# A change to a kernel

A Trainium2 kernel in raw Bass. Each change is traced through the code before it is run; then its result is given, and at the end why.

## The inputs

From the reference program:

~~~python
D_MODEL = 1024
BATCH = 1
SEQ = 2048
DEPTH = 1
D_MIX = D_MODEL
D_LRU = D_MIX // 2
D_HY = D_MIX - D_LRU
LRU_HEADS = 8
LRU_HEAD_DIM = D_LRU // LRU_HEADS
LRU_CONV = 4
LRU_C = 8.0
HY_ORDER = 2
HY_CONV = 3
HY_BANDS = 16
HY_EMB = 2 * HY_BANDS + 1
HY_FFN = 64
HY_FAST_DECAY_PCT = 0.3
HY_SLOW_DECAY_PCT = 1.5
HY_DECAY_TARGET = 1e-2
D_IN = 2 * D_LRU + (HY_ORDER + 1) * D_HY
N_GROUPS = 4
EXPERTS_PER_GROUP = 8
N_EXPERTS = N_GROUPS * EXPERTS_PER_GROUP
TOP_K = 2
D_EXPERT = D_MODEL // 2
MOE_BLOCK = 128
EPS = 1e-6
kernel_name = "hybrid_lru_hyena_hmoe_encoder"
~~~

The reference program's inputs, by name, type and shape:

~~~text
x: float32 [1, 2048, 1024]
norm_mix_g: float32 [1, 1024]
w_in: float32 [1, 1024, 2560]
lru_conv_w: float32 [1, 4, 512]
lru_conv_b: float32 [1, 512]
lru_wr_f: float32 [1, 8, 64, 64]
lru_br_f: float32 [1, 512]
lru_wi_f: float32 [1, 8, 64, 64]
lru_bi_f: float32 [1, 512]
lru_lambda_f: float32 [1, 512]
lru_wr_b: float32 [1, 8, 64, 64]
lru_br_b: float32 [1, 512]
lru_wi_b: float32 [1, 8, 64, 64]
lru_bi_b: float32 [1, 512]
lru_lambda_b: float32 [1, 512]
hy_conv_w: float32 [1, 3, 1536]
hy_conv_b: float32 [1, 1536]
hy_filt_w1: float32 [1, 33, 64]
hy_filt_b1: float32 [1, 64]
hy_filt_freq1: float32 [1, 64]
hy_filt_w2: float32 [1, 64, 64]
hy_filt_b2: float32 [1, 64]
hy_filt_freq2: float32 [1, 64]
hy_filt_w3: float32 [1, 64, 2048]
hy_skip: float32 [1, 2, 512]
grp_norm_lru_g: float32 [1, 512]
grp_norm_hy_g: float32 [1, 512]
w_out: float32 [1, 1024, 1024]
norm_ffn_g: float32 [1, 1024]
router_group_w: float32 [1, 1024, 4]
router_group_b: float32 [1, 4]
router_expert_w: float32 [1, 1024, 32]
router_expert_b: float32 [1, 32]
exp_w1: float32 [1, 32, 1024, 512]
exp_w3: float32 [1, 32, 1024, 512]
exp_w2: float32 [1, 32, 512, 1024]
norm_final_g: float32 [1024]
~~~

## The kernel

This version passes the check below. Parts that the changes do not touch are left out, as marked.

~~~python
import math
from contextlib import ExitStack
import numpy as np
import concourse.bass as bass
from concourse import mybir
from concourse.bass import ds
P = 128
SEQ, D = 2048, 1024
CH = 512
KC = D // P
CT = CH // P
NCHUNK = SEQ // 512
EPS = 1e-6
N = 2 * SEQ
R = 64
N1, N2 = P, N // P
HALF = N1 // 2
PAIRS = N2 // 2
NT = 16
N_GROUPS, PER_GROUP = 4, 8
N_EXP = N_GROUPS * PER_GROUP
# ... lines 22 to 31 left out
    def __init__(self, eng, sem, base=0):
        self.eng, self.sem, self.base, self.n = eng, sem, base, 0
# ... lines 34 to 70 left out
def in_place(nc, ctx, name, shape):
    offset = -(-nc.sbuf_base // 32) * 32
    low = ctx.enter_context(nc.sbuf_tensor(f"{name}_lo", shape, F32R))
    return low, nc.alloc_sbuf_tensor_at(f"{name}_raw", shape, F32, offset=offset)
def norm_and_filters(nc, dram, h_hi, h_lo, X, invn, ident, marks):
# ... lines 76 to 80 left out
    with ExitStack() as ctx:
        sb = lambda name, shape, dt=F32: ctx.enter_context(nc.sbuf_tensor(name, shape, dt))
        sem = PhaseSemaphores(nc, ctx)
        marks["w_at"] = -(-nc.sbuf_base // 32) * 32
        ka1, acc_flat = sb("ka1", [P, 2 * CH]), sb("acc", [P, 2 * CH])
        marks["w_raw_at"] = -(-nc.sbuf_base // 32) * 32
        zz = sb("zz", [P, SEQ])
        w_first = nc.alloc_sbuf_tensor_at("w_first", [P, 2, KC, P], F32, offset=marks["w_raw_at"])
# ... lines 89 to 101 left out
        skip = [dec[R * o:R * o + 1, 0, o, :] for o in range(2)]
# ... lines 103 to 122 left out
        def _(sp):
            sp.dma_start(feats, dram["feats"]).then_inc(feats_in, 16)
            for h in range(2):
                sp.dma_start(w1[:, R * h:R * h + R], dram["hy_filt_w1"].rearrange("o i j -> (o i) j")).then_inc(feats_in, 16)
            for q, name in enumerate(("hy_filt_b1", "hy_filt_freq1", "hy_filt_b2", "hy_filt_freq2")):
                for h in range(2):
                    sp.dma_start(vec[R * h:R * h + R, q:q + 1], dram[name].rearrange("o n -> n o")).then_inc(vec_in, 16)
            sp.wait_ge(w2_zero, 1)
            for h in range(2):
                sp.dma_start(w2[0:R, R * h:R * h + R], dram["hy_filt_w2"].rearrange("o i j -> (o i) j")).then_inc(w2_in, 16)
            sp.dma_start(gain[:, :], dram["norm_mix_g"].rearrange("o d -> (o d)").partition_broadcast(P)).then_inc(gain_in, 16)
            sp.dma_start(ident[:, :], dram["ident"]).then_inc(ident_in, 16)
            for h in range(2):
                src = dram["hy_filt_w3"].rearrange("o i (d r c) -> (o i) d r c", d=2, r=2)[:, h]
                sp.dma_start(w3[R * h:R * h + R, :, :], src).then_inc(f_in, 16)
# ... lines 138 to 171 left out
        def _(pe):
# ... lines 173 to 181 left out
            for i in range(NT):
# ... lines 183 to 185 left out
                for k in range(KC):
                    last = pe.transpose(pa[i % 2][:, k // 4, k % 4 * P:(k % 4 + 1) * P], X[:, i, k * P:(k + 1) * P], ident[:, :])
# ... lines 188 to 191 left out
            def generate(j):
                if j >= 2:
                    pe.wait_ge(k_ready, j - 1)
                for o in range(2):
                    for h in range(2):
                        rows, out = slice(R * h, R * h + R), slice(R * (h ^ o), R * (h ^ o) + R)
                        last = pe.matmul(pk[j % 2][out, o, :], view[rows, j], w3[rows, o, :], start=True, stop=True)
# ... lines 199 to 230 left out
        def _(act):
# ... lines 232 to 240 left out
            def root(n):
                act.wait_ge(ms_ready, n + 1)
                half = slice(n * NT // 2, (n + 1) * NT // 2)
                act.activation(rstd[:, half], rstd[:, half], ACT.Sqrt).then_inc(rstd_ready, 1)
            def turned(first, last):
                for i in range(first, last):
                    act.wait_ge(tp_ready, i + 1)
                    act.activation(X[:, i, :], pa[i % 2].rearrange("p a n -> p (a n)"), ACT.Copy).then_inc(evacuated, 1)
# ... lines 249 to 257 left out
            act.activation(zz[0:R, :], arg[0:R, :], ACT.Sin).then_inc(mlp_sin, 1)
            act.activation(zz[R:P, 1:SEQ][:, ::-1], arg[R:P, 1:SEQ], ACT.Sin).then_inc(mlp_sin, 1)
# ... lines 260 to 265 left out
            def evacuate(i):
# ... lines 267 to 269 left out
                act.activation(kst[:, i % 3], pa[i % 2][:, :, :], ACT.Copy).then_inc(kst_ready, 1)
# ... lines 271 to 273 left out
            for j in range(2, N2):
                magnitude(j)
                evacuate(j - 2)
                if j % 2 == 0 or j == N2 - 1:
                    i = min(j // 2 - 1, NT - 1) if j < N2 - 1 else NT - 1
                    act.activation(h_hi[:, i, :], X[:, i, :], ACT.Copy).then_inc(high, 1)
# ... lines 280 to 282 left out
        def _(dve):
            step = Steps(dve, steps)
            def mean_square(n):
                half = slice(n * NT // 2, (n + 1) * NT // 2)
# ... lines 287 to 310 left out
            dve.memset(zz[R:P, 0:1], 0.0)
# ... lines 312 to 329 left out
            for o in range(2):
                dve.scalar_tensor_tensor(out=skip[o], in0=pk[0][R * o:R * o + 1, o, :], scalar=EPS, in1=skip[o], op0=ALU.add, op1=ALU.mult).then_inc(norm_ready, 1)
            dve.wait_ge(norm_ready, 2)
            dve.wait_ge(abs_ready, 1)
            for o in range(2):
                first = kt0[R * o:R * o + 1, o, :]
# ... lines 336 to 343 left out
Q_CONV_W, Q_CONV_B, Q_BR, Q_BI, Q_LAM = 0, 4, (5, 7), (6, 8), (9, 10)
Q_HW, Q_HB, Q_GA, N_Q = 11, 20, 23, 25
Q_EXP = (25, 26)
def project_and_lru(nc, dram, h_hi, h_lo, invn, ident, ps, marks):
    with ExitStack() as ctx:
        sb = lambda name, shape, dt=F32: ctx.enter_context(nc.sbuf_tensor(name, shape, dt))
        sem = PhaseSemaphores(nc, ctx)
        assert marks["w_at"] == -(-nc.sbuf_base // 32) * 32
        w_hi = sb("wp_hi", [P, 2, KC, P], F32R)
        assert marks["w_raw_at"] == -(-nc.sbuf_base // 32) * 32
        w_lo, w_raw = in_place(nc, ctx, "wp", [P, 2, KC, P])
# ... lines 355 to 360 left out
        I, Q = [spread_out.rearrange("p b l g n -> p (b l g n)"), hc[:, 1, :]], tst.rearrange("p t n -> p (t n)")
# ... lines 362 to 379 left out
        after = lambda f, n=3: 4 * f + n + 1
# ... lines 381 to 392 left out
        halves = [slice(R * h, R * h + R) for h in range(2)]
        w_v = dram["w_in"].rearrange("o (k p) n -> p (o k) n", p=P)
        def at_least(eng, s, count):
            if count > 0:
                eng.wait_ge(s, count)
        marks.update(weighed=weighed, xraw=xraw, WG=WG, fs=fs, mm_done=mm_done, evac=evac, tr_evac=tr_evac, xc_ready=xc_ready, sa_out=sa_out,
                     gates_done=after(gate_place[CT - 1] + 3), projected=after(place["g", CT - 1]))
        block = yield sem
        @block.sync
        def _(sp):
# ... lines 403 to 405 left out
            def load_gates(c):
                for g, name in enumerate(gates):
                    for h in range(2):
                        src = dram[name].rearrange("o h i j -> (o h) i j")[c * 2 + h]
                        sp.dma_start(WG[R * h:R * h + R, g, R * h:R * h + R], src).then_inc(wg_in, 16)
# ... lines 411 to 413 left out
            rows = [("lru_conv_w", Q_CONV_W), ("lru_conv_b", Q_CONV_B), ("lru_br_f", 5), ("lru_bi_f", 6),
# ... lines 415 to 417 left out
            for name, q in rows:
# ... lines 419 to 458 left out
        def _(pe):
            def project(j):
                f, s = place[TILES[j]], j % 2
                pe.wait_ge(w_low, j + 1)
                for n in range(NCHUNK):
                    at_least(pe, evac, after(f - 1, n))
                    out = pj[n].rearrange("p (t q) -> p t q", q=P)
                    for k in range(KC):
                        cols = slice(k * P, k * P + P)
                        hi, lo = h_hi[:, 4 * n:4 * n + 4, cols], h_lo[:, 4 * n:4 * n + 4, cols]
                        for i, (w, h) in enumerate(((w_hi, hi), (w_hi, lo), (w_lo, hi))):
                            last = pe.matmul(out, w[:, s, k, :], h, start=(k == 0 and i == 0), stop=(k == KC - 1 and i == 2))
# ... lines 471 to 473 left out
                    if j == 0 and n == 0:
                        pe.wait_ge(par_in, 16 * 12)
                        pe.transpose(tp[0][:, 0:P], prow[:, :], ident[:, :]).then_inc(pt_t, 1)
# ... lines 477 to 484 left out
            def gate_quarters(c):
                pe.wait_ge(xc_ready, c + 1)
                pe.wait_ge(wg_in, 16 * 8 * (c + 1))
                for kind in range(2):
                    for n in range(NCHUNK):
# ... lines 490 to 492 left out
                        for d in range(2):
                            for h in range(2):
                                rows, out = halves[h], halves[h ^ d]
                                last = pe.matmul(pj[b + d][out, :], WG[rows, 2 * d + kind, R * h:R * h + R], xc[rows, n * 512:(n + 1) * 512],
                                                 start=True, stop=True)
                            last.then_inc(mm_done, 1)
            def transposes(s):
                pe.wait_ge(hc_ready, s + 1)
                v = hc[:, s % 2, :].rearrange("p (q l) -> p l q", l=NT)
                for b in range(4):
                    at_least(pe, tr_evac, group(s) + b - 3)
                    for q in range(4):
                        last = pe.transpose(tp[b][:, q * P:(q + 1) * P], v[:, 4 * b + q], ident[:, :])
                    last.then_inc(tr_done, 1)
            def spread(c, b):
                pe.wait_ge(tr_evac, c * PER_C + SPREAD + (0 if b < 2 else 2 * b - 2))
                for g in range(2):
                    h = slice(g * HALF, g * HALF + HALF)
# ... lines 511 to 528 left out
        def _(act):
            col = lambda q, c: PT[:, q, c:c + 1]
            col_of = lambda q, c, d: (PT_swapped if c and d else PT)[:, q, c:c + 1]
            def high(j):
                at_least(act, w_in[j % 2], 16 * (j // 2))
                act.activation(w_hi[:, j % 2], raw_tile(j), ACT.Copy).then_inc(w_high, 1)
            def evacuate(f, out, func=ACT.Copy, bias=None, chunks=range(NCHUNK)):
# ... lines 536 to 542 left out
            def evacuate_tile(j, out, func=ACT.Copy):
# ... lines 544 to 550 left out
            def evacuate_turned(s):
                if s % 3 != 1:
                    at_least(act, tst_out, 16 * (s // 3 * 2 + (s % 3) // 2))
                for b in range(4):
                    act.wait_ge(tr_done, group(s) + b + 1)
                    act.activation(tst[:, 4 * b:4 * b + 4, :], tp[b].rearrange("p (t n) -> p t n", n=P), ACT.Copy).then_inc(tr_evac, 1)
            def evacuate_spread(c, b):
                first = c * PER_C + SPREAD
                at_least(act, sa_out[b % 2], 32 * c + 16 * (b // 2))
                for g in range(2):
                    act.wait_ge(tr_done, first + 2 * b + g + 1)
                    act.activation(spread_out[:, b % 2, :, g, :], tp[2 * b % 4 + g].rearrange("p (t n) -> p t n", n=P), ACT.Copy).then_inc(tr_evac, 1)
# ... lines 563 to 638 left out
        def _(dve):
# ... lines 640 to 645 left out
            def low(j):
                dve.wait_ge(w_high, j + 1)
                dve.tensor_tensor(w_lo[:, j % 2], raw_tile(j), w_hi[:, j % 2].bitcast(F32), ALU.subtract).then_inc(w_low, 1)
# ... lines 649 to 679 left out
            def lru_scan(d):
                o = slice(None, None, -1) if d else slice(None)
# ... lines 682 to 687 left out
            def gate_result(c):
                by_row = lambda a: a.rearrange("p (n q) -> p n q", n=HALF)
                for n in range(NCHUNK):
                    rows = slice(n * HALF // NCHUNK, (n + 1) * HALF // NCHUNK)
                    dve.wait_ge(evac, after(place["g", c], n))
                    last = dve.tensor_tensor(Q.rearrange("p (q n) -> p n q", n=HALF)[:, rows], by_row(T[0])[:, rows], by_row(G)[:, rows], ALU.mult)
# ... lines 694 to 716 left out
            step(dve.tensor_tensor(taps, taps, invn[:, :, :].unsqueeze(1).broadcast_to([P, 3, 2, CT]), ALU.mult))
# ... lines 718 to 746 left out
def conv(nc, dram, h_at, ps, marks):
    with ExitStack() as ctx:
        sb = lambda name, shape, dt=F32: ctx.enter_context(nc.sbuf_tensor(name, shape, dt))
        sem = PhaseSemaphores(nc, ctx)
        K = 1024
        at = lambda name, shape, offset, dt=F32: nc.alloc_sbuf_tensor_at(name, shape, dt, offset=offset)
# ... lines 753 to 755 left out
        w_hi, w_lo = at("wo_hi", [P, KC, D], marks["w_at"], F32R), at("wo_lo", [P, KC, D], marks["w_at"] + 32 * K, F32R)
        w_raw = at("wo_raw", [P, KC, D], marks["w_at"] + 32 * K)
        marks["wo"] = w_hi, w_lo
# ... lines 759 to 854 left out
        def _(pe):
            def k_product(n):
# ... lines 857 to 864 left out
                for r in range(2):
                    for t in range(2):
                        h = slice(t * HALF, t * HALF + HALF)
                        last = pe.matmul(pk[n % 2][h, r, :], forward(p, t, r), kin[n % 3][:, t, :], start=True, stop=True)
                last.then_inc(k_mm, 1)
            def z_product(n):
# ... lines 871 to 874 left out
                for r in range(2):
                    for t in range(2):
                        h = slice(t * HALF, t * HALF + HALF)
                        last = pe.matmul(pz[h, r, :], forward(p, t, r), zin[n % 3][:, t, :], start=True, stop=True)
                    last.then_inc(z_mm, 1)
            def inverse(n):
# ... lines 881 to 885 left out
                for r, y, done in ((0, yr, yr_ready), (1, yi, yi_ready)):
                    pe.wait_ge(done, n + 1)
                    for t in range(2):
                        h = slice(t * HALF, t * HALF + HALF)
# ... lines 890 to 901 left out
            def collect(out, l):
# ... lines 903 to 906 left out
                for g in range(2):
                    h = slice(g * HALF, g * HALF + HALF)
                    last = pe.matmul(out[h, :], ia[:, :], stage[:, l // 2 % 3, l % 2 * 2 + g, :], start=True, stop=True)
                last.then_inc(i_mm, 1)
            def spread(bank, l):
# ... lines 912 to 915 left out
                for g in range(2):
                    h = slice(g * HALF, g * HALF + HALF)
# ... lines 918 to 932 left out
        def _(act):
            def signal(n):
                for r in range(2):
# ... lines 936 to 938 left out
                    act.activation(zs[:, n % 2, r, :], pz[:, r, :], ACT.Copy).then_inc(zs_ready, 1)
            def result(n):
# ... lines 941 to 943 left out
                act.activation(qo[:, n % 2], pq[:, :, :], ACT.Copy).then_inc(q_evac, 1)
            def high(k):
                if k % 2 == 0:
                    act.wait_ge(wo_in[k // 2], 16)
                act.activation(w_hi[:, k, :], w_raw[:, k, :], ACT.Copy, scale=gAB[:, k // 4, k % 4:k % 4 + 1]).then_inc(w_high, 1)
# ... lines 949 to 958 left out
            for l in range(NT):
# ... lines 960 to 963 left out
                act.activation(spread_out[:, c % 3, l % 2 * 2, :], (pz, *pk)[l % 3][:, 0, :], ACT.Copy).then_inc(a_act, 1)
# ... lines 965 to 978 left out
        def _(dve):
            def products(n):
                dve.wait_ge(k_mm, n + 1)
                for r, out in ((0, by_r), (1, by_i)):
# ... lines 983 to 986 left out
                    dve.tensor_tensor(out[:, n % 2], pk[n % 2][:, :, :], zs[:, n % 2, r, :].unsqueeze(1).broadcast_to([P, 2, CH]), ALU.mult).then_inc(prod, 1)
# ... lines 988 to 990 left out
                both = dve.tensor_tensor(yi[:, n % 2, :], by_r[:, n % 2, 1, :], by_i[:, n % 2, 0, :], ALU.add)
                if n % PAIRS == 0:
                    both.then_inc(y0_i, 1)
                    dve.wait_ge(y0_i, n // PAIRS + 1)
                    both = dve.tensor_copy(yi[0:1, n % 2, :], by_i[0:1, n % 2, 1, :])
                both.then_inc(yi_ready, 1)
            def low(k):
                dve.wait_ge(w_high, k + 1)
                dve.scalar_tensor_tensor(out=w_lo[:, k, :], in0=w_raw[:, k, :], scalar=gAB[:, k // 4, k % 4:k % 4 + 1], in1=w_hi[:, k, :].bitcast(F32),
# ... lines 1000 to 1029 left out
            low(KC - 1)
        yield
def transform_tables():
# ... lines 1033 to 1042 left out
        th = 2 * np.pi * np.outer(n2, j + N1 * n(N2)) / N
        B[j, 0, :, 0], B[j, 1, :, 0], B[j, 0, :, 1], B[j, 1, :, 1] = np.cos(th), np.sin(th), -np.sin(th), np.cos(th)
        Inv[j, 0, :, 0], Inv[j, 1, :, 0], Inv[j, 0, :, 1], Inv[j, 1, :, 1] = np.cos(th).T, -np.sin(th).T, np.sin(th).T, np.cos(th).T
    B[0, 0, :, 0, 0], B[0, 0, :, 1, 0] = 1, (-1.0) ** n2
    Inv[0, 0, 0, 0], Inv[0, 1, 0, 0] = 1, (-1.0) ** n2
    for s in range(1, N2):
        part, k = (0, N1 * s) if s < N2 // 2 else (1, HALF + N1 * (s - N2 // 2))
        th = 2 * np.pi * n2 * k / N
        B[0, part, :, 0, s], B[0, part, :, 1, s] = np.cos(th), -np.sin(th)
        Inv[0, 0, s, part], Inv[0, 1, s, part] = 2 * np.cos(th), -2 * np.sin(th)
    IA /= N
    fwd = B.reshape(N2, 2, 2 * N2, 2, N2)
    full = np.zeros((N2, 2, 2 * N2, 2, 2, N2))
    inv = np.zeros((PAIRS, 2, 2, N2, 2, 2, 2 * N2))
    for jj in range(2):
        full[:, jj, :, :, jj] = fwd[:, jj]
        inv[:, :, jj, :, :, jj] = Inv.reshape(PAIRS, 2, 2, 2, N2, 2 * N2)[:, :, jj].transpose(0, 1, 3, 2, 4)
    f = np.float32
    pos, t = n(SEQ, dtype=f), np.linspace(0, 1, SEQ, dtype=f)
    bands = np.linspace(1e-4, 15, 16, dtype=f)
    ang = (f(2 * math.pi / SEQ) * pos)[:, None] * bands
    feats = np.concatenate([t[:, None], np.cos(ang), np.sin(ang)], -1).T
    deltas = np.abs(np.linspace(math.log(1e-2) / 1.5, math.log(1e-2) / 0.3, CH, dtype=f))
    back = np.concatenate([np.zeros(1, f), t[1:][::-1]])
    decay = np.exp(-np.concatenate([t, back])[:, None] * deltas).reshape(N1, N2, CH)
    out = dict(fa_filter=np.stack([F, np.roll(F, HALF, 0)], 1), fa_signal=np.concatenate([F[:HALF], F[:HALF]]), inv_a=IA,
# ... lines 1069 to 1075 stand in the diff
        sem = PhaseSemaphores(nc, ctx)
# ... lines 1077 to 1083 stand in the diff
        yt = sb("yt", [P, 4, CH])
        y_hi, y_lo = sb("y_hi", [P, 2, 2, CH], F32R), sb("y_lo", [P, 2, 2, CH], F32R)
# ... lines 1086 to 1098 stand in the diff
        ia_in, par_in, ones_ready = sem("ia5_in", 0), sem("par5_in", 0), sem("ones5_ready", 0)
        i_mm, gated, z_squared, z_turned, zb_round, zb_split = (sem(n, 0) for n in ("i5_mm", "gated5", "z5_squared", "z5_turned", "zb_round", "zb_split"))
        sq_ready, sum1, sum2, ssq_mm, ya_round, ya_split = (sem(n, 0) for n in ("sq_ready", "sum1", "sum2", "ssq_mm", "ya_round", "ya_split"))
# ... lines 1102 to 1108 stand in the diff
        by_k = lambda a: a.rearrange("p (k n) -> p k n", k=4)
        block = sem.begin()
        def at_least(eng, s, count):
            if count > 0:
                eng.wait_ge(s, count)
        @block.sync
        def _(sp):
            load = lambda dst, src: sp.dma_start(dst, src).then_inc(par_in, 16)
            def load_stage(c):
                at_least(sp, i_mm, 2 * c - 4)
                sp.dma_start(stage[:, c % 3], dram["SI"][1][:, 4 * c:4 * c + 4, :]).then_inc(stage_in[c % 3], 16)
            def load_gate(b):
                at_least(sp, gated, 4 * b - 4)
                sp.dma_start(gate[:, b % 2], dram["L"][1][:, 4 * b:4 * b + 4, :]).then_inc(gate_in[b % 2], 16)
            def load_y(t):
                at_least(sp, ya_split, t - 3)
                sp.dma_start(yt[:, t % 4], dram["YT"][t].rearrange("p k n -> p (k n)")).then_inc(y_in[t % 4], 16)
            def load_x(t):
                at_least(sp, x2_ready, 2 * t - 2)
                for g in range(2):
                    sp.dma_start(xt[HALF * g:HALF * g + HALF, t % 2, :], x_t[t, g]).then_inc(x_in[t % 2], 16)
            load_stage(0)
            load_gate(0)
            sp.dma_start(ia[:, :], dram["inv_a"]).then_inc(ia_in, 16)
            load_y(0)
# ... lines 1134 to 1139 stand in the diff
            load(rb[:, N_GROUPS:NL], dram["router_expert_b"].rearrange("o d -> (o d)").partition_broadcast(P))
            load(gain[:, :], dram["norm_ffn_g"].rearrange("o d -> (o d)").partition_broadcast(P))
            load_x(1)
            load_stage(2)
            load_y(2)
            load_y(3)
            load_gate(1)
            for name, table in tables.items():
                sp.dma_start(table[:, :], dram[name]).then_inc(table_in, 16)
            for t in range(NT):
                if t % 2 == 0 and t // 2 + 3 < NT // 2:
                    load_stage(t // 2 + 3)
                if t % 4 == 3 and t // 4 + 2 < NT // 4:
                    load_gate(t // 4 + 2)
                if t + 4 < NT:
                    load_y(t + 4)
                if t + 2 < NT:
                    load_x(t + 2)
            sp.wait_ge(table_in, 16 * len(tables))
# ... lines 1159 to 1164 stand in the diff
                pool.tensor_tensor(sq[:, s, 0:256], sq[:, s, 0:256], sq[:, s, 256:512], ALU.add).then_inc(sum1, 1)
                pool.wait_ge(sum1, t + 1)
                pool.tensor_tensor(sq[:, s, 0:128], sq[:, s, 0:128], sq[:, s, 128:256], ALU.add).then_inc(sum2, 1)
        @block.tensor
        def _(pe):
            def collect(t):
                pe.wait_ge(stage_in[t // 2 % 3], 16 * (t // 6) + 16)
                at_least(pe, zb_split, t)
                for g in range(2):
                    rows = slice(g * HALF, g * HALF + HALF)
                    last = pe.matmul(pz[rows, :], ia[:, :], stage[:, t // 2 % 3, t % 2 * 2 + g, :], start=True, stop=True)
                last.then_inc(i_mm, 1)
            def turn_z(t):
                pe.wait_ge(gated, t + 1)
                for q in range(4):
                    last = pe.transpose(pz[:, q * P:(q + 1) * P], z[:, t % 2, q * P:(q + 1) * P], ident[:, :])
                last.then_inc(z_turned, 1)
            def half(t, part, banks, done):
                for c in range(2):
                    for k in range(4):
                        for i, (y, w) in enumerate(((y_hi, w_hi), (y_hi, w_lo), (y_lo, w_hi))):
                            last = pe.matmul(banks[c][:, :], y[:, t % 2, part, k * P:k * P + P], w[:, 4 * part + k, c * 512:(c + 1) * 512],
                                             start=(k == 0 and i == 0), stop=(k == 3 and i == 2))
                    last.then_inc(done, 1)
            def transposes(t):
                pe.wait_ge(h_ready, t + 1)
                at_least(pe, hT_ready, 2 * t)
                for k in range(KC):
# ... lines 1193 to 1205 stand in the diff
            turn_z(0)
# ... lines 1207 to 1223 stand in the diff
                at_least(pe, x2_ready, 2 * t)
# ... lines 1225 to 1233 stand in the diff
                s = t % 2
                act.wait_ge(y_in[t % 4], 16 * (t // 4) + 16)
                at_least(act, ssq_mm, t - 1)
                act.activation(sq[:, s, :], yt[:, t % 4, :], ACT.Square).then_inc(sq_ready, 1)
                at_least(act, projB, 2 * t - 2)
                act.activation(y_hi[:, s, 0, :], yt[:, t % 4, :], ACT.Copy).then_inc(ya_round, 1)
            def second_half(t):
                s = t % 2
                act.wait_ge(gated, t + 1)
                at_least(act, ms, t - 1)
                at_least(act, s2_ready, t - 1)
                at_least(act, z_squared, t)
                act.activation(junk[:, 0:CH], z[:, s, :], ACT.Square, accum_out=st[:, s, 8:9]).then_inc(z_squared, 1)
                act.wait_ge(z_turned, t + 1)
                act.activation(y_hi[:, s, 1, :], pz[:, :], ACT.Copy).then_inc(zb_round, 1)
# ... lines 1249 to 1257 stand in the diff
                s, q = t % 2, t % 4
                act.wait_ge(ms_inv, t + 1)
                act.activation(st[:, s, 4:6], st[:, s, 2:4], ACT.Sqrt).then_inc(rms_ready, 1)
# ... lines 1261 to 1266 stand in the diff
                act.dma_start(dram["X2"][t], X2[:, q, :]).then_inc(x2_out[q], 16)
                at_least(act, s2_ready, t)
                act.wait_ge(z_squared, min(t + 2, NT))
                act.activation(junk[:, :], X2[:, q, :], ACT.Square, accum_out=st[:, s, 9:10]).then_inc(s2_ready, 1)
# ... lines 1271 to 1285 stand in the diff
                    dve.wait_ge(gate_in[t // 4 % 2], 16 * (t // 8) + 16)
                at_least(dve, z_turned, t - 1)
                at_least(dve, z_squared, t - 1)
                dve.tensor_tensor(z[:, t % 2, :], pz[:, :], gate[:, t // 4 % 2, t % 4, :], ALU.mult).then_inc(gated, 1)
            def split_a(t):
                s = t % 2
                dve.wait_ge(ya_round, t + 1)
                at_least(dve, projB, 2 * t - 2)
                dve.tensor_tensor(y_lo[:, s, 0, :], yt[:, t % 4, :], y_hi[:, s, 0, :].bitcast(F32), ALU.subtract).then_inc(ya_split, 1)
            def split_b(t):
                s = t % 2
                dve.wait_ge(zb_round, t + 1)
                dve.tensor_tensor(y_lo[:, s, 1, :], pz[:, :], y_hi[:, s, 1, :].bitcast(F32), ALU.subtract).then_inc(zb_split, 1)
            apply_gate(0)
            split_a(0)
            split_b(0)
            for t in range(NT):
                s, q = t % 2, t % 4
                dve.wait_ge(ssq_mm, t + 1)
                dve.wait_ge(z_squared, t + 1)
                at_least(dve, rms_ready, t - 1)
                dve.tensor_scalar(st[:, s, 1:2], st[:, s, 8:9], 1.0 / CH, EPS, ALU.mult, ALU.add)
                dve.tensor_scalar(st[:, s, 0:1], psq[:, 0:1], 1.0 / CH, EPS, ALU.mult, ALU.add).then_inc(ms, 1)
                dve.wait_ge(ms, t + 1)
                dve.reciprocal(st[:, s, 2:4], st[:, s, 0:2]).then_inc(ms_inv, 1)
                if t + 1 < NT:
                    apply_gate(t + 1)
                dve.wait_ge(rms_ready, t + 1)
                dve.wait_ge(x_in[s], 32 * (t // 2) + 32)
                for c in range(2):
                    cols = slice(c * 512, (c + 1) * 512)
                    dve.wait_ge(projA, 2 * t + c + 1)
                    dve.scalar_tensor_tensor(out=xt[:, s, cols], in0=pA[c][:, :], scalar=st[:, s, 4:5], in1=xt[:, s, cols],
# ... lines 1319 to 1326 stand in the diff
                dve.wait_ge(xa_ready, 2 * t + 2)
                for c in range(2):
                    cols = slice(c * 512, (c + 1) * 512)
                    dve.wait_ge(projB, 2 * t + c + 1)
                    dve.scalar_tensor_tensor(out=X2[:, q, cols], in0=pB[c][:, :], scalar=st[:, s, 5:6], in1=xt[:, s, cols],
                                             op0=ALU.mult, op1=ALU.add).then_inc(x2_ready, 1)
                dve.wait_ge(s2_ready, t + 1)
                dve.tensor_scalar(st[:, s, 10:11], st[:, s, 9:10], 1.0 / D, EPS, ALU.mult, ALU.add).then_inc(ms2, 1)
                dve.wait_ge(ms2, t + 1)
                dve.reciprocal(st[:, s, 6:7], st[:, s, 10:11]).then_inc(ms2_inv, 1)
                dve.wait_ge(rs2, t + 1)
                at_least(dve, h_out[s], 16 * (t // 2))
                at_least(dve, tr, 2 * t - 2)
                if t == 0:
# ... lines 1341 to 1348 stand in the diff
    with ExitStack() as ctx:
        sem = PhaseSemaphores(nc, ctx)
        cursor = dict(wy=marks["wy_at"], xg=marks["xg_at"])
        def put(where, name, shape, dt=F32):
            offset = -(-cursor[where] // 32) * 32
            cursor[where] = offset + math.prod(shape[1:]) * (2 if dt == F16 else 4)
            return nc.alloc_sbuf_tensor_at(name, shape, dt, offset=offset)
        tri, ones, pos8, thr, tok, line, again, pad = (tables[n] for n in ("tri", "ones", "pos8", "thr", "tok", "line", "again", "pad"))
        hit16, row16, col16 = (put("wy", n, [P, 2, NT, width], F16) for n, width in (("hit16", IDX_COLS), ("row16", P), ("col16", IDX_COLS)))
        row, col = put("wy", "row", [P, 2, NT, P], F32R), put("wy", "col", [P, 2, NT, 2, IDX_COLS], F32R)
        gates, g_hi, g_lo, slots = put("wy", "gates", [P, 2, NT]), put("wy", "g_hi", [P, 2, NT], F32R), put("wy", "g_lo", [P, 2, NT], F32R), put("wy", "slots", [P, 2, NT], I32)
        sb = lambda name, shape, dt=F32: put("xg", name, shape, dt)
        blank = sb("blank", [P, IDX_COLS])
        place_i, place = sb("place_i", [P, 2, 2, NT], I32), sb("place", [P, 2, 2, NT])
        m4, c4, o4 = sb("m4", [P, NT]), sb("c4", [P, NT, 4]), sb("o4", [P, NT, 4])
        e4, gp = sb("e4", [P, NT, 4]), sb("gp", [P, NT])
        t32, sel = sb("t32", [P, NT, N_GROUPS, PER_GROUP]), sb("sel", [P, NT, PER_GROUP])
        m1, m2, c8 = sb("m1", [P, NT]), sb("m2", [P, NT]), sb("c8", [P, NT, PER_GROUP])
        o1, o2 = sb("o1", [P, NT, PER_GROUP]), sb("o2", [P, NT, PER_GROUP])
        M = [sb(f"M{i}", [P, NT, N_GROUPS, PER_GROUP]) for i in range(2)]
        Ms = sb("Ms", [P, N_EXP, NT])
        base, total = sb("base", [P, N_EXP * NT]), sb("total", [P, N_EXP])
        over = sb("over", [P, N_EXP, NT - 1])
        nb, cum = sb("nb", [P, N_EXP]), sb("cum", [P, N_EXP])
        pos = sb("pos", [P, NT, N_EXP])
        sl = sb("sl", [P, 2, NT])
        ex, one1 = sb("ex", [P, NT]), sb("one1", [P, NT])
        assert cursor["wy"] <= marks["wy_end"] and cursor["xg"] <= marks["xg_end"]
        pp, pt, pr, pw = marks["banks"]
# ... lines 1378 to 1381 left out
        marks.update(idx_set=idx_set, weight_mm=weight_mm, weight_set=weight_set)
        block = yield sem
        @block.tensor
        def _(pe):
# ... lines 1386 to 1388 left out
            pe.matmul(pt[:, :], ones[:, :], rhs, start=True, stop=True).then_inc(counted, 1)
# ... lines 1390 to 1403 left out
        def _(act):
# ... lines 1405 to 1408 left out
            for c in range(2):
                act.wait_ge(hit, BASE + 2 * c + 2)
                act.activation(row[:, c, :, :], row16[:, c, :, :], ACT.Copy).then_inc(row_ready, 1)
        @block.vector
        def _(dve):
            step = Steps(dve, steps)
            tt = lambda out, a, b, op: step(dve.tensor_tensor(out, a, b, op))
            over_last = lambda a, n: a.unsqueeze(len(a.shape)).broadcast_to([*a.shape, n])
            def first_max(x, m, c, onehot, n):
                place = pos8[:, 0:n].unsqueeze(1).broadcast_to([P, NT, n])
# ... lines 1419 to 1424 left out
            lg, le = LG[:, :, 0:N_GROUPS], LG[:, :, N_GROUPS:NL].rearrange("p t (g e) -> p t g e", g=N_GROUPS)
# ... lines 1426 to 1433 left out
            for i, o in enumerate((o1, o2)):
                tt(M[i][:, :, :, :], over_last(o4[:, :, :], PER_GROUP), o[:, :, :].unsqueeze(2).broadcast_to([P, NT, N_GROUPS, PER_GROUP]), ALU.mult)
# ... lines 1436 to 1444 left out
            step(dve.tensor_tensor_scan(base[:, 1:], pt[:, 0:NT * N_EXP - 1], again[:, 1:], 0.0, ALU.add, ALU.mult))
            by_e = lambda a: a.rearrange("p (e t) -> p e t", t=NT)
            by_t = lambda a: a.rearrange("p (e t) -> p t e", t=NT)
            tt(total[:, :], by_e(base)[:, :, NT - 1], by_e(pt)[:, :, NT - 1], ALU.add)
            tt(over[:, :, :], over_last(total[:, :], NT - 1), thr[:, :].unsqueeze(1).broadcast_to([P, N_EXP, NT - 1]), ALU.is_gt)
# ... lines 1450 to 1458 left out
            tt(pos[:, :, :], pos[:, :, :], cum[:, :].unsqueeze(1).broadcast_to([P, NT, N_EXP]), ALU.add)
# ... lines 1460 to 1466 left out
            across = lambda a, n: a.unsqueeze(1).broadcast_to([P, NT, n])
# ... lines 1468 to 1489 left out
def experts(nc, dram, nblk, idx, spot, weight, ident, marks):
    with ExitStack() as ctx:
        sb = lambda name, shape, dt=F32: ctx.enter_context(nc.sbuf_tensor(name, shape, dt))
        sem = PhaseSemaphores(nc, ctx)
        FT = D_EXP // P
        SLABS = KC + FT
        PAIRS, H_PAIRS = SLABS // 2, KC // 2
        marks["raw_at"] = -(-nc.sbuf_base // 32) * 32
        raw = sb("w_raw", [P, SLABS, D])
        marks["wh_at"] = -(-nc.sbuf_base // 32) * 32
        wh = [sb("wh_hi", [P, KC, D], F32R), sb("wh_lo", [P, KC, D], F32R)]
        marks["wy_at"] = nc.sbuf_base
        wy = [sb("wy_hi", [P, 2 * FT, D], F32R), sb("wy_lo", [P, 2 * FT, D], F32R)]
        marks["wy_end"] = nc.sbuf_base
        cur, cur_spot = sb("curidx", [P, 1], I32), sb("curspot", [P, 1], I32)
        marks["xg_at"] = nc.sbuf_base
        xg = sb("xg", [P, D])
        x_hi, x_lo = sb("x_hi", [P, KC, P], F32R), sb("x_lo", [P, KC, P], F32R)
# ... lines 1508 to 1510 left out
        marks["xg_end"] = nc.sbuf_base
        bank = lambda name: ctx.enter_context(nc.psum_tensor(name, [P, 512], F32))
        p1, p3, pta = bank("p1"), bank("p3"), bank("pta")
        px, py = [bank("px0"), bank("px1")], [bank("pyy0"), bank("pyy1")]
# ... lines 1515 to 1545 left out
        def _(sp):
            with sp.Fori(0, N_EXP) as e:
                for j in range(SLABS):
                    sp.wait_ge(lowered, BASE + (e - 1) * PAIRS + j // 2 + 1)
                    parts = [("exp_w1", 0, j), ("exp_w3", 1, j)] if j < KC else [("exp_w2", 0, j - KC)]
# ... lines 1551 to 1555 left out
        def _(pool):
# ... lines 1557 to 1566 left out
            def scatter(B):
# ... lines 1568 to 1571 left out
                pool.indirect_dma_start(out=rows, out_offset=bass.IndirectOffsetOnAxis(ap=cur_spot[:, :], axis=0),
# ... lines 1573 to 1576 left out
            rows = dram["X2"].rearrange("t p d -> (t p) d")
# ... lines 1578 to 1592 left out
        def _(pe):
# ... lines 1594 to 1600 left out
            def transpose_x(B):
                pe.wait_ge(xg_in, B * 16 + 16)
                for h in range(2):
                    pe.wait_ge(xlo_ready, BASE + B * 2 + h - 1)
                    for k in range(4 * h, 4 * h + 4):
                        last = pe.transpose(px[h][:, (k % 4) * P:(k % 4 + 1) * P], xg[:, k * P:(k + 1) * P], ident[:, :])
                    last.then_inc(trx, 1)
            def transpose_a():
                for k in range(FT):
                    last = pe.transpose(pta[:, k * P:(k + 1) * P], a[:, k * P:(k + 1) * P], ident[:, :])
# ... lines 1611 to 1625 left out
            def body(e, B):
                pe.wait_ge(a_ready, BASE + B + 1)
                for k in range(KC):
# ... lines 1629 to 1632 left out
                    for acc, cols in ((p1, slice(0, D_EXP)), (p3, slice(D_EXP, 2 * D_EXP))):
                        mm = products(acc, x_hi, x_lo, k, wh[0][:, k, cols], wh[1][:, k, cols], KC)
# ... lines 1635 to 1644 left out
        def _(act):
            def split_x(B):
                for h in range(2):
                    act.wait_ge(trx, BASE + B * 2 + h + 1)
                    act.activation(x_hi[:, 4 * h:4 * h + 4, :], px[h].rearrange("p (k n) -> p k n", k=4), ACT.Copy).then_inc(xhi_ready, 1)
            def split_a(B):
                act.wait_ge(tra, BASE + B + 1)
                act.activation(a_hi[:, :, :], pta.rearrange("p (k n) -> p k n", k=FT), ACT.Copy).then_inc(ahi_ready, 1)
            def store_y(B):
                act.wait_ge(y_done, BASE + B + 1)
                act.wait_ge(y_added, BASE + B)
                for c in range(2):
                    copy = act.activation(yb[:, c * 512:(c + 1) * 512], py[c][:, :], ACT.Copy, scale=weight[:, ds(B, 1)])
                copy.then_inc(y_evac, 1)
            def split_w(e, B, r, some=range(PAIRS)):
                for pair in some:
                    j = 2 * pair
                    for slab in (j, j + 1):
                        act.wait_ge(raw_in[slab], BASE + (e + 1) * (32 if slab < KC else 16))
                    if pair < H_PAIRS:
                        act.wait_ge(used, BASE + B * KC + j + 2 - KC)
                        place = wh[0][:, j:j + 2, :]
                    else:
                        act.wait_ge(y_done, BASE + B + 1)
                        place = wy[0][:, r * FT + j - KC:r * FT + j - KC + 2, :]
                    act.activation(place, raw[:, j:j + 2, :], ACT.Copy).then_inc(rounded, 1)
# ... lines 1671 to 1675 left out
            def body(e, B):
                split_a(B)
                store_y(B)
                act.wait_ge(used, BASE + B * KC + KC)
# ... lines 1680 to 1688 left out
        def _(dve):
# ... lines 1690 to 1697 left out
            def split_w(e, B, r, some=range(PAIRS)):
                for pair in some:
                    j = 2 * pair
                    dve.wait_ge(rounded, BASE + e * PAIRS + pair + 1)
                    hi, lo = (w[:, j:j + 2, :] if pair < H_PAIRS else v[:, r * FT + j - KC:r * FT + j - KC + 2, :] for w, v in zip(wh, wy))
# ... lines 1703 to 1719 left out
def final_norm(nc, dram, marks):
    with ExitStack() as ctx:
        sem = PhaseSemaphores(nc, ctx)
        at = lambda name, shape, offset: nc.alloc_sbuf_tensor_at(name, shape, F32, offset=offset)
# ... lines 1724 to 1771 left out
        yield
def routing_tables():
    tau, p = np.arange(NT), np.arange(P)
    return dict(tri=np.triu(np.ones((P, P), np.float32), 1), ones=np.ones((P, P), np.float32),
                pos8=np.broadcast_to(np.arange(8, dtype=np.float32) - 99, (P, 8)).copy(),
                thr=np.broadcast_to(P * np.arange(1, NT, dtype=np.float32), (P, NT - 1)).copy(),
                tok=(tau[None] * P + p[:, None] + 1).astype(np.float32), pad=(SEQ + 1 + p[:, None]).astype(np.float32), line=np.broadcast_to(np.arange(P, dtype=np.float32), (P, P)).copy(),
                again=np.broadcast_to(np.tile((tau > 0).astype(np.float32), N_EXP), (P, N_EXP * NT)).copy())
def build(nc, dram):
    for name, shape, dt in (("L", [2, P, NT, CH], F32), ("YT", [NT, P, CT, P], F32), ("KA", [2, P, N2, CH], F32), ("SA", [2, P, N2, CH], F32), ("SI", [2, P, N2, CH], F32),
                            ("H2", [SEQ, D], F32), ("X2", [NT + 1, P, D], F32)):
        dram[name] = nc.dram_tensor(f"scratch_{name}", shape, dt, kind="Internal").ap()
    with ExitStack() as ctx:
        sb = lambda stack, name, shape, dt=F32: stack.enter_context(nc.sbuf_tensor(name, shape, dt))
        ident = sb(ctx, "ident", [P, P])
        dram["gAB"] = gAB = sb(ctx, "gAB", [P, 2, CT])
        marks = {}
        with ExitStack() as phase:
            h_at = -(-nc.sbuf_base // 32) * 32
            h_hi = sb(phase, "h_hi", [P, NT, D], F32R)
            h_lo, X = in_place(nc, phase, "h", [P, NT, D])
            invn = sb(phase, "invn", [P, 2, CT])
            norm_and_filters(nc, dram, h_hi, h_lo, X, invn, ident, marks)
            ps = [phase.enter_context(nc.psum_tensor(f"ps{n}", [P, 2, CH], F32)) for n in range(4)]
            run_together(nc, project_and_lru(nc, dram, h_hi, h_lo, invn, ident, ps, marks), conv(nc, dram, h_at, ps, marks))
        LG = sb(ctx, "LG", [P, NT, N_GROUPS + N_EXP])
# ... lines 1798 to 1804 stand in the diff
_INS = ["x", "norm_mix_g", "w_in", "lru_conv_w", "lru_conv_b", "lru_wr_f", "lru_br_f", "lru_wi_f", "lru_bi_f", "lru_lambda_f",
        "lru_wr_b", "lru_br_b", "lru_wi_b", "lru_bi_b", "lru_lambda_b", "hy_conv_w", "hy_conv_b",
        "hy_filt_w1", "hy_filt_b1", "hy_filt_freq1", "hy_filt_w2", "hy_filt_b2", "hy_filt_freq2", "hy_filt_w3", "hy_skip",
        "grp_norm_lru_g", "grp_norm_hy_g", "w_out", "norm_ffn_g", "router_group_w", "router_group_b",
        "router_expert_w", "router_expert_b", "exp_w1", "exp_w3", "exp_w2", "norm_final_g"]
def kernel(**inputs):
    import numpy as _np
    import concourse.bacc as _bacc
    from concourse import mybir as _mybir
    from concourse.bass_utils import run_bass_kernel_spmd as _run
    nc = _bacc.Bacc("TRN2", target_bir_lowering=False, num_devices=1)
    arrays, dram = {}, {}
    tables = {**transform_tables(), **routing_tables()}
    for name, a in [*((n, inputs[n]) for n in _INS), *tables.items()]:
        a = _np.ascontiguousarray(a)
        arrays[f"in_{name}_dram"] = a
        dram[name] = nc.dram_tensor(f"in_{name}_dram", a.shape, _mybir.dt.from_np(a.dtype), kind="ExternalInput").ap()
    dram["out"] = nc.dram_tensor("out_0_dram", (1, SEQ, D), F32, kind="ExternalOutput").ap()
    build(nc, dram)
    r = _run(nc, [arrays], core_ids=[0])
    return r.results[0]["out_0_dram"]
~~~

## The check

Each version is built for the chip and then run in the instruction-level simulator with its race detector on. The run must end, and the outputs must be finite and agree with the reference within bounds. A version can fail by a data race, a semaphore race, a deadlock, NaN or inf, wrong values, a read of memory that it has not written, or a refusal by the build. The simulator fills memory that was never written with NaN and refuses most reads of bytes that still belong to an earlier tile.

## Change 1, to the kernel above

~~~diff
--- before.py
+++ after.py
@@ -1069,7 +1069,7 @@
                fwd_b=full.reshape(N2, P, P).transpose(1, 0, 2), inv_b=inv.reshape(PAIRS, P, 2, P).transpose(1, 0, 2, 3),
                feats=feats, decay=np.stack([decay, np.roll(decay, HALF, 0)], 2), ident=np.eye(P))
     return {k: np.ascontiguousarray(v, dtype=f) for k, v in out.items()}
-def output_projection(nc, dram, LG, w_hi, w_lo, ident, tables):
+def output_projection(nc, dram, LG, w_hi, w_lo, ident, tables, marks):
     NL = N_GROUPS + N_EXP
     with ExitStack() as ctx:
         sb = lambda name, shape, dt=F32: ctx.enter_context(nc.sbuf_tensor(name, shape, dt))
@@ -1077,7 +1077,7 @@
         ia = sb("ia5", [P, HALF])
         stage, gate, z = sb("stage5", [P, 3, 4, CH]), sb("gate5", [P, 2, 4, CH]), sb("z5", [P, 2, CH])
         X2 = sb("X2", [P, 4, D])
-        rw = sb("rw", [P, KC, NL])
+        rw, both = sb("rw", [P, KC, R]), sb("both", [P, NL])
         rb = sb("rb", [P, NL])
         gain = sb("gain_ffn", [P, D])
         ones = sb("ones5", [P, 2])
@@ -1086,13 +1086,14 @@
         xt = sb("xt", [P, 2, D])
         sq = sb("sq", [P, 2, CH])
         h = sb("h", [P, 2, D])
-        hT = sb("hT5", [P, KC, P])
+        hT, lgS = nc.alloc_sbuf_tensor_at("hT5", [P, KC, 2, P], F32, offset=marks["w_at"] + 64 * 1024), sb("lgS", [P, 2 * P])
         junk = sb("junk5", [P, D])
         st = sb("st5", [P, 2, 12])
         bank = lambda name: ctx.enter_context(nc.psum_tensor(name, [P, 512], F32))
         pA, pB, pt = [bank("pA0"), bank("pA1")], [bank("pB0"), bank("pB1")], [bank("ph0"), bank("ph1")]
         pz, small = bank("pz5"), bank("small5")
-        pl, psq = small[:, 0:NL], small[:, P:P + 2]
+        lgT, pl, psq = small[:, 0:2 * P], small[:, 2 * P:2 * P + 2 * NL].rearrange("p (t n) -> p t n", n=NL), small[:, 3 * P:3 * P + 2]
+        assert nc.sbuf_base <= marks["w_at"] and marks["w_at"] + 72 * 1024 <= nc.sbuf_usable_end
         stage_in, gate_in = [sem(f"stage5_in{s}", 0) for s in range(3)], [sem(f"gate5_in{s}", 0) for s in range(2)]
         y_in, x_in = [sem(f"y_in{s}", 0) for s in range(4)], [sem(f"x5_in{s}", 0) for s in range(2)]
         table_in = sem("table_in", 0)
@@ -1102,7 +1103,8 @@
         ms, ms_inv, rms_ready = sem("ms5", 0), sem("ms5_inv", 0), sem("rms5", 0)
         projA, projB, xa_ready, x2_ready = (sem(n, 0) for n in ("projA", "projB", "xa_ready", "x2_ready"))
         s2_ready, ms2, ms2_inv, rs2, h_ready = (sem(n, 0) for n in ("s2_ready", "ms2", "ms2_inv", "rs2", "h_ready"))
-        tr, hT_ready, lg_mm, lg_ready = (sem(n, 0) for n in ("tr5", "hT_ready", "lg_mm", "lg_ready"))
+        tr, hT_ready, lg_mm, lg_copied, folded, lg_ready = (sem(n, 0) for n in ("tr5", "hT_ready", "lg_mm", "lg_copied", "folded", "lg_ready"))
+        rw_zero, both_ready = sem("rw_zero", 0), sem("both_ready", 0)
         h_out, x2_out = [sem(f"h_out{s}", 0) for s in range(2)], [sem(f"x2_out{q}", 0) for q in range(4)]
         N_W = 5
         x_t = dram["x"].rearrange("o (n l g) d -> l g n (o d)", g=2, l=NT)
@@ -1134,6 +1136,7 @@
             load_x(0)
             load_stage(1)
             load_y(1)
+            sp.wait_ge(rw_zero, 1)
             load(rw[:, :, 0:N_GROUPS], dram["router_group_w"].rearrange("o (k p) n -> p (o k) n", p=P))
             load(rw[:, :, N_GROUPS:NL], dram["router_expert_w"].rearrange("o (k p) n -> p (o k) n", p=P))
             load(rb[:, 0:N_GROUPS], dram["router_group_b"].rearrange("o d -> (o d)").partition_broadcast(P))
@@ -1159,6 +1162,8 @@
         @block.gpsimd
         def _(pool):
             pool.memset(ones[:, :], 1.0).then_inc(ones_ready, 1)
+            pool.memset(rw[:, :, NL:R], 0.0).then_inc(rw_zero, 1)
+            pool.tensor_tensor(both[:, :], ident[:, 0:NL], ident[:, R:R + NL], ALU.add).then_inc(both_ready, 1)
             for t in range(NT):
                 s = t % 2
                 pool.wait_ge(sq_ready, t + 1)
@@ -1193,13 +1198,22 @@
                     last = pe.transpose(pt[k // 4][:, (k % 4) * P:(k % 4 + 1) * P], h[:, t % 2, k * P:(k + 1) * P], ident[:, :])
                     if k % 4 == 3:
                         last.then_inc(tr, 1)
-            def logits(t):
-                pe.wait_ge(hT_ready, 2 * t + 2)
-                at_least(pe, lg_ready, t)
-                pe.wait_ge(ms, min(t + 3, NT))
+            def logits(n, tiles=slice(0, 2)):
+                pe.wait_ge(hT_ready, 4 * n + 2 * tiles.stop)
+                at_least(pe, lg_copied, n)
+                pe.wait_ge(ms, min(2 * n + 4, NT))
                 for k in range(KC):
-                    last = pe.matmul(pl, hT[:, k, :], rw[:, k, :], start=(k == 0), stop=(k == KC - 1))
+                    rows = slice(k % 2 * R, k % 2 * R + R)
+                    last = pe.matmul(lgT[rows, tiles.start * P:tiles.stop * P], rw[:, k, :], hT[:, k, tiles, :].rearrange("p t n -> p (t n)"),
+                                     start=(k < 2), stop=(k >= KC - 2))
                 last.then_inc(lg_mm, 1)
+            def fold(n):
+                pe.wait_ge(lg_copied, n + 1)
+                at_least(pe, lg_ready, n)
+                pe.wait_ge(ms, min(2 * n + 5, NT))
+                for i in range(2):
+                    last = pe.matmul(pl[:, i, :], lgS[:, i * P:(i + 1) * P], both[:, :], start=True, stop=True)
+                last.then_inc(folded, 1)
             pe.wait_ge(ones_ready, 1)
             pe.wait_ge(ia_in, 16)
             collect(0)
@@ -1207,17 +1221,22 @@
             for t in range(NT):
                 pe.wait_ge(sum2, t + 1)
                 at_least(pe, ms, t)
-                at_least(pe, lg_ready, t - 2)
+                at_least(pe, lg_copied, t // 2 - 1)
+                at_least(pe, lg_ready, (t - 3) // 2)
                 pe.matmul(psq, sq[:, t % 2, 0:P], ones[:, :], start=True, stop=True).then_inc(ssq_mm, 1)
                 if t + 1 < NT:
                     collect(t + 1)
                 pe.wait_ge(ya_split, t + 1)
                 at_least(pe, xa_ready, 2 * t)
                 half(t, 0, pA, projA)
-                if t == 2:
+                if t == 3:
                     pe.wait_ge(par_in, 16 * N_W)
-                if t >= 2:
-                    logits(t - 2)
+                    pe.wait_ge(both_ready, 1)
+                if t >= 3:
+                    if t % 2:
+                        logits((t - 3) // 2)
+                    else:
+                        fold((t - 4) // 2)
                 if t + 1 < NT:
                     turn_z(t + 1)
                 pe.wait_ge(zb_split, t + 1)
@@ -1225,9 +1244,11 @@
                 half(t, 1, pB, projB)
                 if t:
                     transposes(t - 1)
-            logits(NT - 2)
+            fold(NT // 2 - 2)
+            logits(NT // 2 - 1, slice(0, 1))
             transposes(NT - 1)
-            logits(NT - 1)
+            logits(NT // 2 - 1, slice(1, 2))
+            fold(NT // 2 - 1)
         @block.scalar
         def _(act):
             def first_half(t):
@@ -1249,9 +1270,13 @@
             def turned(t):
                 for b in range(2):
                     act.wait_ge(tr, 2 * t + b + 1)
-                    at_least(act, lg_mm, t)
-                    act.activation(hT[:, 4 * b:4 * b + 4, :], by_k(pt[b]), ACT.Copy).then_inc(hT_ready, 1)
+                    at_least(act, lg_mm, t // 2)
+                    act.activation(hT[:, 4 * b:4 * b + 4, t % 2, :], by_k(pt[b]), ACT.Copy).then_inc(hT_ready, 1)
                 act.dma_start(dram["H2"][t * P:t * P + P, :], h[:, t % 2, :]).then_inc(h_out[t % 2], 16)
+            def copy_logits(n):
+                act.wait_ge(lg_mm, n + 1 + n // (NT // 2 - 1))
+                at_least(act, folded, n)
+                act.activation(lgS[:, :], lgT, ACT.Copy).then_inc(lg_copied, 1)
             first_half(0)
             second_half(0)
             for t in range(NT):
@@ -1261,6 +1286,8 @@
                 if t + 1 < NT:
                     first_half(t + 1)
                     second_half(t + 1)
+                if t >= 3 and t % 2:
+                    copy_logits((t - 3) // 2)
                 if t:
                     turned(t - 1)
                 act.wait_ge(x2_ready, 2 * t + 2)
@@ -1271,15 +1298,16 @@
                 act.wait_ge(ms2_inv, t + 1)
                 act.activation(st[:, s, 7:8], st[:, s, 6:7], ACT.Sqrt).then_inc(rs2, 1)
             turned(NT - 1)
+            copy_logits(NT // 2 - 1)
             for s in range(2):
                 act.wait_ge(h_out[s], 16 * (NT // 2))
             for q in range(4):
                 act.wait_ge(x2_out[q], 16 * (NT // 4))
         @block.vector
         def _(dve):
-            def add_bias(t):
-                dve.wait_ge(lg_mm, t + 1)
-                dve.tensor_tensor(LG[:, t, :], pl, rb[:, :], ALU.add).then_inc(lg_ready, 1)
+            def add_bias(n):
+                dve.wait_ge(folded, n + 1)
+                dve.tensor_tensor(LG[:, 2 * n:2 * n + 2, :], pl, rb[:, :].unsqueeze(1).broadcast_to([P, 2, NL]), ALU.add).then_inc(lg_ready, 1)
             def apply_gate(t):
                 dve.wait_ge(i_mm, t + 1)
                 if t % 4 == 0:
@@ -1319,8 +1347,8 @@
                                              op0=ALU.mult, op1=ALU.add).then_inc(xa_ready, 1)
                 if t + 1 < NT:
                     split_a(t + 1)
-                if t >= 2:
-                    add_bias(t - 2)
+                if t >= 4 and t % 2 == 0:
+                    add_bias((t - 4) // 2)
                 if t + 1 < NT:
                     split_b(t + 1)
                 at_least(dve, x2_out[q], 16 * (t // 4))
@@ -1341,8 +1369,8 @@
                     dve.wait_ge(par_in, 16 * N_W)
                 dve.scalar_tensor_tensor(out=h[:, s, :], in0=X2[:, q, :], scalar=st[:, s, 7:8],
                                          in1=gain[:, :], op0=ALU.mult, op1=ALU.mult).then_inc(h_ready, 1)
-            for t in (NT - 2, NT - 1):
-                add_bias(t)
+            for n in (NT // 2 - 2, NT // 2 - 1):
+                add_bias(n)
 def route(nc, LG, weight, idx, spot, nblk, tables, marks):
     NL = N_GROUPS + N_EXP
     FAR = 99.0
@@ -1798,7 +1826,7 @@
         weight, idx, spot = sb(ctx, "weight", [P, IDX_COLS]), sb(ctx, "idx", [P, IDX_COLS], I32), sb(ctx, "spot", [P, IDX_COLS], I32)
         nblk = sb(ctx, "nblk", [P, 2, N_EXP], I32)
         tables = {name: sb(ctx, f"{name}_table", list(dram[name].shape)) for name in ("tri", "ones", "pos8", "thr", "tok", "line", "again", "pad")}
-        output_projection(nc, dram, LG, *marks["wo"], ident, tables)
+        output_projection(nc, dram, LG, *marks["wo"], ident, tables, marks)
         routing, expert = route(nc, LG, weight, idx, spot, nblk, tables, marks), experts(nc, dram, nblk, idx, spot, weight, ident, marks)
         final = final_norm(nc, dram, marks)
         run_together(nc, routing, expert, final, allocate=(expert, routing, final))
~~~

### Trace

1. The diff, hunk by hunk.
 - `output_projection` gains `marks`.
 - `rw` widens to [P, KC, 64], and `both` [P, 36] is new.
 - `hT` becomes [P, KC, 2, P] at `marks["w_at"] + 64 * 1024`, and `lgS` [P, 256] is new.
 - Bank `small5` is recut: `lgT` in columns 0:256, `pl` in 256:328, `psq` in 384:386. An assert on space is added.
 - New semaphores are `lg_copied`, `folded`, `rw_zero` and `both_ready`.
 - SP waits on `rw_zero`; Pool adds a memset and an add.
 - PE gets paired `logits(n)` and `fold(n)`, and its loop and tail are rescheduled.
 - ACT gets `copy_logits`, and `turned` changes its slot and wait.
 - DVE `add_bias` works on pairs. The call site passes `marks`.

2. Space. The stack changes by +896 (`rw`), +144 (`both`), +1024 (`lgS`) and -4096 (`hT`), so it shrinks. `hT` takes 8*2*128*4 = 8192 bytes, which is exactly w_at+64K to w_at+72K. `wo_hi` and `wo_lo` are 32 KiB each and end at w_at+64K. `w_at` lies past two 64 KiB tensors and some small ones, near 129 KiB, so the top is near 201 KiB, below the roughly 208 KiB the Trainium skill (SBUF) gives as usable. The stack below it adds up to about 118,408 bytes of phase tensors plus roughly 8 KiB of outer ones, under `w_at`; `IDX_COLS` is left out, but the old stack was larger. The assert holds as far as can be formed.

3. Are the new operands all written? `rw[:, :, 36:64]` comes from the Pool memset, and 0:36 from two DMAs. SP issues those after `rw_zero`, and PE waits `par_in` at 16*5, which covers both. `both` is the sum of two identity slices and is guarded by `both_ready` at t == 3. Rows 36:64 and 100:128 of `lgT` receive zeros from the padding, so `lgS` is fully written.

4. Arithmetic. Even k accumulates into rows 0:64 and odd k into 64:128, with start at k=0 and k=1. The two halves occupy different quadrants, so neither start clears the other's bits. `both[p, n]` is 1 at p=n and p=64+n, so `fold` adds the two row halves and turns tokens onto partitions. `LG[:, 2n:2n+2, :]` receives the right tiles. Values agree.

5. `hT` reuse. `turned(t)` waits `lg_mm >= t//2`. Tile 2 overwrites slot 0 after `lg_mm` 1, which is `logits(0)`, the reader of tiles 0 and 1. Tile 15 waits for 7, which is `logits(6)`. The split `logits(7, slice(0, 1))` reads slot 0 only and waits `hT_ready >= 30`, met by tile 14. Its second part waits for 32. `copy_logits(7)` waits 7+1+7//7 = 9, the count after both parts. These counts are consistent.

6. Does the loop hang? At t=3, `logits(0)` needs `hT_ready` 4 (`turned(1)`, ACT trip 2) and `ms` 4 (the start of DVE trip 3). `turn_z(4)` follows, then ACT's `second_half(4)` and `copy_logits(0)`. At t=4, `psq` waits `lg_copied >= 1`; `fold(0)` waits `ms >= 5`; DVE trip 4 reaches `add_bias(0)` after `projA`. At t=5, `psq` waits `lg_ready >= 1`. The tail order is fold(6), logits(7) first part, transposes(15), second part, fold(7); each wait has an earlier increment. No cycle appears.

7. Is bank `small5` kept to one engine at a time in the loop? The Trainium skill (PSUM) says to guard by bank × quadrant rather than by address, and reads against reads count too.
 - `logits(n)` at t=2n+3 waits `ms >= 2n+4`, so DVE has read `psq`.
 - `psq(2n+4)` waits `lg_copied >= n+1`, so ACT has finished.
 - `fold(n)` waits `ms >= 2n+5`.
 - `psq(2n+5)` waits `lg_ready >= (2n+2)//2 = n+1`, so `add_bias(n)` is over before PE proceeds to `logits(n+1)`.
 For n=0: 4, 1, 5, 1. For n=5 (t=13, 14, 15): 14, 6, 15, 6. The loop is closed, and the `psq` wait protects `logits(n+1)` from `add_bias(n)`.

8. Does the tail have that protection? After the loop there is no `psq(16)`. PE runs `fold(6)`, which raises `folded` to 7 and frees DVE's `add_bias(6)` to read `pl` (columns 256:328, all partitions). PE then runs `logits(7, slice(0, 1))`, whose waits are `hT_ready >= 30`, `lg_copied >= 7` and `ms >= 16`. None of these follows `add_bias(6)`: `lg_copied` 7 comes from `copy_logits(6)`, before `fold(6)`; `ms` 16 comes from early in DVE trip 15; `hT_ready` 30 comes from `turned(14)` on ACT. The old `logits` had `at_least(pe, lg_ready, t)`; the diff removed it and left `lg_ready >= n` only in `fold`.

9. Does an indirect chain order them? `transposes(15)` waits `h_ready` 16, which DVE raises before `add_bias(6)`, not after. `logits(7, slice(1, 2))` waits `hT_ready` 32, derived from that, so it is unordered against `add_bias(6)` as well. In the other direction `add_bias(6)` waits `folded >= 7` only, which precedes both parts. `copy_logits(7)` waits `lg_mm >= 9` and `folded >= 7`, so ACT's read of the bank is also unordered against DVE's. The first wait on `lg_ready >= 7` is in `fold(7)`.

10. Does it matter with disjoint columns? Data bytes do not overlap (0:256 against 256:328), and a start clears bits, not data. The pair is nonetheless a TensorE write and a VectorE read in one bank and all its quadrants. By likely timing, `logits(7)`'s first part finishes while DVE is still in trip 15, and its second part comes after the transposes, so an actual overlap in time is unlikely; a detector going by ordering would still report it.

11. Forecast. Space, values, counts and progress close. The one gap is the tail of `small5`: `add_bias(6)` against `logits(7)`, with `copy_logits(7)` as a second unordered party. It holds on every schedule as a missing order, so a bank conflict is expected. The remaining doubt is whether a conflict between disjoint columns is judged by order or by simulated time.

Verdict before the run: it fails with a data race (chance of passing: 36 in 100).

### Result

The version failed with a data race.

~~~text
PsumBankConflict: PSUM bank conflict (core 0): DVE READ(small5) and the earlier PE WRITE(small5) both use PSUM bank 7, partitions 0-31, and nothing orders them: the earlier instruction is PE instruction #4120 and engine DVE is only synchronized with PE instructions through #4113.
Prior Instruction I-8620 :  PE Matmult out=[dt.float32@small5_set:[[512, 64], [1, 128]]] in=[dt.float32@hT5_7053_set+1536:[[2048, 128], [1, 128]], dt.float32@rw_set+384:[[512, 128], [1, 64]]] start_tensor_calc=False stop_tensor_calc=True tile_size=(128, 64) tile_position=(0, 0) 
Current Instruction I-9693 : DVE TensorTensor wait:S[folded]>=7 out=[dt.float32@LG_set+432:[[576, 128], [1, 72]]] in=[dt.float32@small5_set+256:[[512, 128], [1, 72]], dt.float32@rb_set:[[36, 128], [0, 2], [1, 36]]] op=AluOpType.add  update:S[lg_ready]++1
~~~

## Trying a fix

Step 8 found it: PE #4120 is the k = 6 matmul of `logits(7, slice(0, 1))`; DVE's `folded` >= 7 covers PE only through #4113, `fold(6)`. PE needs `lg_ready` >= 7 before that first part, which also orders the second part and `copy_logits(7)`.

~~~diff
--- before.py
+++ after.py
@@ -1246,4 +1246,5 @@
                     transposes(t - 1)
             fold(NT // 2 - 2)
+            pe.wait_ge(lg_ready, NT // 2 - 1)
             logits(NT // 2 - 1, slice(0, 1))
             transposes(NT - 1)
~~~

`add_bias(6)` raises `lg_ready` to 7 before PE writes the bank again. No cycle forms: `fold(6)` has already run, and DVE trip 15 needs only PE work issued inside the loop. The eighth increment follows `fold(7)`, so it cannot race with the wait. In the loop the `psq` waits already order the bank. What remains is a fault in the later phases, which this stop may have hidden. Chance of passing: 90 in 100.

The patched version passed the check.

The pass confirms that this one wait closes the tail, and that no later fault was hidden behind the stop; the patched version was not run on a chip. It cures the fault. It gives up the chance that `logits(7, slice(0, 1))` runs on PE while DVE is still in trip 15, since `add_bias(6)` comes only after that trip's `h_ready`. No other printed place needs the same wait.

## Why change 1 failed

The rule is the one of the Trainium skill's PSUM page: two engines are kept apart by bank and quadrant, not by columns. By that page overlapping accesses raise an error and can return wrong data on a chip; whether these two would overlap is not run. Before the change, `logits` itself carried `at_least(pe, lg_ready, t)`, so its tail calls were ordered like those in the loop.

The trace in hindsight. The forecast of a failure was right, and step 8 decided it. The result settles step 11's doubt: disjoint columns are judged by order. Step 10's timing is a guess that no run shows, and step 2's space total rested partly on the left-out `IDX_COLS`; the build got past it. Step 9's further pairs, the second part and `copy_logits(7)`, are not in the message; the patched version orders both, the second through `lg_mm` 9.

To carry over. When several results share one PSUM bank and a software-pipelined loop is rescheduled, check that every order between two engines on one bank and quadrant which the loop's waits give also holds in the drained tail, by the same wait or by another chain, even where the columns are disjoint.
